# A change to a kernel

A Trainium2 kernel in raw Bass. Each change is traced through the code before it is run; then its result is given, and at the end why.

## The inputs

From the reference program:

~~~python
D_MODEL = 1024
BATCH = 1
SEQ = 256
DEPTH = 2
CHUNK = 64
Q_BLOCK = 128
N_MIXERS = 3
EPS = 1e-6
RET_HEADS = 4
RET_DK = D_MODEL
RET_DV = 2 * D_MODEL
RET_HK = RET_DK // RET_HEADS
RET_HV = RET_DV // RET_HEADS
RET_IN = 2 * RET_DK + 2 * RET_DV
ROPE_BASE = 10000.0
FOX_HEADS = 16
FOX_HD = 64
FOX_W = FOX_HEADS * FOX_HD
FOX_IN = 4 * FOX_W + FOX_HEADS
FOX_FORGET_BIAS = 2.0
GLA_HEADS = 4
GLA_DK = D_MODEL // 2
GLA_DV = D_MODEL
GLA_HK = GLA_DK // GLA_HEADS
GLA_HV = GLA_DV // GLA_HEADS
GLA_RANK = 16
GLA_TAU = 16.0
GLA_IN = 2 * GLA_DK + 2 * GLA_DV + GLA_RANK
MAX_POS_OFFSET = 100000
DEEPNORM_ALPHA = (2.0 * DEPTH) ** 0.25
DEEPNORM_BETA = (8.0 * DEPTH) ** -0.25
LN_EPS = 1e-5
NEG_INF = -1e30
CONV_KERNEL = 31
SHORT_KERNEL = 3
NSA_HEADS = 16
NSA_KV_HEADS = 4
NSA_GROUP = NSA_HEADS // NSA_KV_HEADS
HEAD_DIM = D_MODEL // NSA_HEADS
CMP_BLOCK = 32
CMP_STRIDE = 16
SLC_BLOCK = 64
SLC_TOP_N = 16
SLC_FORCED_LOCAL = 2
FORCE_BONUS = 1e4
WINDOW = 512
NSA_QBLK = 64
def setup_inputs(seed=0):
    out = dict(first_inputs(seed))
    for name, value in second_inputs(seed + 1).items():
        if name != "x":
            out[name + "_2"] = value
    return out
def setup_inputs(seed=0):
    import zlib
    import numpy as np
    out = dict(_drawn_inputs(seed))
    spreads = {}
    factors = {'norm_g': 3.479,
     'fox_b_f': 3.172,
     'fox_q_gain': 8.0,
     'fox_k_gain': 8.0,
     'final_g': 48.484,
     'conf_b_dw_2': 36.952,
     'conf_ln_g_2': 93.876,
     'conf_ln_b_2': 109.505}
    for name, (base, spread) in spreads.items():
        noise = np.random.default_rng([zlib.crc32(name.encode()), seed]).standard_normal(out[name].shape)
        drawn = base * np.exp(spread * noise) if base else spread * noise
        out[name] = __import__('jax').numpy.asarray(drawn.astype(out[name].dtype))
    for name, factor in factors.items():
        out[name] = (out[name] * factor).astype(out[name].dtype)
    return out
~~~

## The kernel

This version passes the check below. Parts that the changes do not touch are left out, as marked.

~~~python
from contextlib import ExitStack
import numpy as np
import concourse.bass as bass
from concourse import mybir
F32 = mybir.dt.float32
I32 = mybir.dt.int32
ACT = mybir.ActivationFunctionType
ALU = mybir.AluOpType
AX = mybir.AxisListType
P = 128
D = 1024
KB = D // P
T = 256
NT = T // P
# ... lines 15 to 29 left out
LN_EPS = 1e-5
ALPHA = float((2.0 * 2) ** 0.25)
BIG = 1e30
RING = 3
UNITS = 4
MOD_BUFS = 5
COLS = 512
ROWS = 4
# ... lines 38 to 60 left out
    half = RHK // 2
# ... lines 62 to 85 left out
CHUNK_AT = {key: n for n, key in enumerate(PLAN)}
PRE = len(PLAN)
# ... lines 88 to 139 left out
BANK_AT = {(name, i): n for n, (name, i, _) in enumerate(BANKS)}
# ... lines 141 to 150 left out
def unit_counted(u):
    name, i = PLAN[u // 2]
    if name in OUT_BANKS:
        return (name, i + 1) in CHUNK_AT or (u % 2 == 0 and (name, i) != ("ffn_down", FB // ROWS))
# ... lines 155 to 157 left out
def unit_bank(u):
    name, i = PLAN[u // 2]
    if name in OUT_BANKS:
# ... lines 161 to 168 stand in the diff
        def sb(name, shape, dt=F32):
            return ctx.enter_context(nc.sbuf_tensor(name, shape, dt))
        def sem(name):
            return ctx.enter_context(nc.semaphore(name))
        ring = sb("ring", [P, RING, ROWS * D])
        F32R = mybir.dt.float32r
        units_at = nc.sbuf_base
        units = sb("units", [P, UNITS, 2, ROWS * D // 2], F32R)
# ... lines 177 to 206 left out
        stats = sb("stats", [P, NT, 2, 6])
        meanvar = sb("meanvar", [P, NT, 2])
# ... lines 209 to 214 left out
        def region(at, *shape):
            n = int(np.prod(shape))
            v = R[:, at:at + n]
            if len(shape) == 2:
                return v.rearrange("p (a b) -> p a b", a=shape[0])
            if len(shape) == 3:
                return v.rearrange("p (a b c) -> p a b c", a=shape[0], b=shape[1])
            return v
# ... lines 223 to 229 left out
        xn = region(0, NT, D)
# ... lines 231 to 239 left out
        acc = region(12288, 3 * D)
        decay = region(12288, RH, T)
        dec_p = region(13312, 2, 3 * P)
        half_rows = X[:, :].rearrange("p (a b) -> p a b", a=2)
        ruT = split_region(0, RV // P, T)
        y_tmp = region(8192, 2, 512)
        wf = region(7424, KB, FH)
        ncumT = X[0:FH, 0:T]
        xn1 = region(8192, NT, D)
        fq_tok, fk_tok = region(0, NT, D), region(2048, NT, D)
# ... lines 250 to 258 left out
        conf_n = region(4336, NT, D)
# ... lines 260 to 264 left out
        final_row = region(14336, D)
# ... lines 266 to 272 left out
        x5T = region(4096, KB, T)
# ... lines 274 to 286 left out
        weights_used = sem("weights_used")
# ... lines 288 to 298 left out
        rows_loaded = sem("rows_loaded")
        final_loaded = sem("final_loaded")
        decay_loaded = sem("decay_loaded")
        bank_filled = sem("bank_filled")
# ... lines 303 to 313 left out
        acc_clear = sem("acc_clear")
# ... lines 315 to 317 left out
        xn_ready = sem("xn_ready")
# ... lines 319 to 321 left out
        x_ready = sem("x_ready")
# ... lines 323 to 352 left out
        out_written = sem("out_written")
        vector_step = sem("vector_step")
# ... lines 355 to 373 left out
        def as_rows(flat, n):
            return flat.rearrange("p (r n) -> p r n", r=n)
# ... lines 376 to 381 left out
        def pre_load(n):
# ... lines 383 to 388 left out
            blocks = chunk_blocks(n)
            return as_rows(ring[:, s], ROWS)[:, 0:blocks, :], rows(ROW_SOURCES[name], ROWS * i, blocks)
        def unit_parts(n, half):
            size = ROWS * D // 2
            src = ring[:, n % RING, half * size:(half + 1) * size]
            dst = [units[:, (2 * n + half) % UNITS, i, :] for i in range(2)]
# ... lines 395 to 399 left out
        def used_units(n):
# ... lines 401 to 407 left out
            blocks = chunk_blocks(n)
# ... lines 409 to 422 left out
        def sweeps(eng, body, before=None):
# ... lines 424 to 435 left out
        block = ctx.enter_context(nc.Block())
        @block.sync
        def _(sp):
            def load_mod(n):
                k, half = n // 2, n % 2
                if n >= 2:
                    sp.wait_ge(mod_used, n - 1)
                sp.dma_start(mod_w[:, n % 2, :], t["mod_w"][1, k * P:(k + 1) * P, half * 1536:(half + 1) * 1536]
                             ).then_inc(mod_filled[n % 2], 16)
            for lo, src in ((V_C, t["c"]), (V_NORM, t["norm_g"]), (V_CB, t["conf_b_dw_2"]),
                            (V_CG, t["conf_ln_g_2"]), (V_CBETA, t["conf_ln_b_2"]),
                            (V_SC, t["sc_w_conv_2"][0]), (V_DW, t["conf_w_dw_2"][0])):
                sp.dma_start(vec_rows[lo:lo + src.shape[0], :], src).then_inc(vec_loaded, 16)
            sp.dma_start(const[:, :], t["const"]).then_inc(const_loaded, 16)
            for k in range(KB):
                if k >= MOD_BUFS:
                    sp.wait_ge(first_used, k - MOD_BUFS + 1)
                sp.dma_start(mod_first[:, k % MOD_BUFS, :], t["mod_w"][0, k * P:(k + 1) * P, :]
                             ).then_inc(first_filled[k % MOD_BUFS], 16)
            for n in range(PRE):
                if n >= RING:
                    sp.wait_ge(unit_ready, 2 * (n - RING) + 2)
                dst, src = pre_load(n)
                sp.dma_start(dst, src).then_inc(slot_filled[n % RING], 16)
# ... lines 460 to 462 left out
            def expert(e, q, more, number):
                for j in range(PER_EXPERT):
                    sp.wait_ge(unit_ready, e * (2 * PER_EXPERT) + 2 * (PRE + j - RING) + 2)
                    if j < 2 * PAIRS:
                        w = t["moe_w_gate_2"] if j % 2 == 0 else t["moe_w_up_2"]
                        src = w[0].rearrange("e (k p) n -> e p k n", p=P)[
                            bass.ds(e - number * NE, 1), :, :, (j // 2) * COLS:(j // 2 + 1) * COLS]
                        dst = as_cols(ring[:, (PRE + j) % RING], KB)
                    else:
                        r = (j - 2 * PAIRS) * ROWS
                        src = t["moe_w_down_2"][0].rearrange("e (r p) n -> e p r n", p=P)[
                            bass.ds(e - number * NE, 1), :, r:r + ROWS, :]
# ... lines 475 to 483 stand in the diff
            def take_bank(name, i):
                n = BANK_AT[name, i]
                if n >= NBANK:
                    who, count = emptied_by(n - NBANK)
                    pe.wait_ge(emptied[who], count)
                return psum[:, n % NBANK, :]
            def wait_emptied(name, i):
                who, count = emptied_by(BANK_AT[name, i])
                pe.wait_ge(emptied[who], count)
            def unit(n, half, view):
                pe.wait_ge(unit_ready, 2 * n + half + 1)
                return [view(units[:, (2 * n + half) % UNITS, i, :]) for i in range(2)]
            def product(dst, left, right, first, last):
# ... lines 497 to 512 stand in the diff
                for half in range(2):
                    w = unit(n, half, lambda a: as_cols(a, 4))
                    for tt in range(NT):
                        for k in range(4):
                            kk = 4 * half + k
                            left = [xr[:, h, kk, tt * P:(tt + 1) * P] for h in range(2)]
                            last = product(banks[tt], left, [a[:, k, :] for a in w], kk == 0, kk == KB - 1)
                        if half == 1:
                            last.then_inc(bank_filled, 1)
                    if half == 0:
                        last.then_inc(weights_used, 1)
            def feature_chunk(name, i):
                n = CHUNK_AT[name, i]
                w = [unit(n, half, lambda a: as_cols(a, 4)) for half in range(2)]
                for g in range(chunk_width(n) // (2 * P)):
                    b = take_bank(name, 2 * i + g)
                    for j in range(2):
                        c = slice((2 * g + j) * P, (2 * g + j + 1) * P)
                        for k in range(KB):
                            last = product(b[:, j * T:(j + 1) * T], [a[:, k % 4, c] for a in w[k // 4]],
                                           [xr[:, h, k, :] for h in range(2)], k == 0, k == KB - 1)
# ... lines 534 to 551 stand in the diff
            for k in range(KB):
                last = nc.tensor.transpose(b[:, k * NVEC:(k + 1) * NVEC], vec_rows[:, k * P:(k + 1) * P],
                                           ident[0:NVEC, 0:NVEC])
            last.then_inc(bank_filled, 1)
            def modulation_columns(i):
# ... lines 557 to 560 left out
                b = take_bank("mod_cols", i)
                for m in range(2 * KB):
                    last = mm(b[:, m:m + 1], acc[:, m * P:(m + 1) * P], ones[:, 0:1], start=True, stop=True)
                last.then_inc(bank_filled, 1)
            def modulation_gate(i):
                for half in range(2):
                    b = take_bank("mod_gate", 2 * i + half)
# ... lines 568 to 575 stand in the diff
                for c in range(2):
                    feature_chunk(name, c)
# ... lines 578 to 583 left out
            def ret_scores(h):
                b = take_bank("ret_s", h)
# ... lines 586 to 589 left out
                last.then_inc(bank_filled, 1)
# ... lines 591 to 593 left out
            for h in range(RH):
# ... lines 595 to 598 left out
                b = take_bank("ret_o", 2 * h)
                mm(b, p[:, 0:P], rv[:, 0, cols_h], start=True, stop=True).then_inc(bank_filled, 1)
                b = take_bank("ret_o", 2 * h + 1)
                mm(b, p[:, P:2 * P], rv[:, 0, cols_h], start=True, stop=False)
                mm(b, p[:, 2 * P:3 * P], rv[:, 1, cols_h], start=False, stop=True).then_inc(bank_filled, 1)
            for h in range(RH):
                pe.wait_ge(ret_u_ready, 2 * (h + 1))
                for g in range(2 * h, 2 * h + 2):
                    b = take_bank("ret_uT", g)
# ... lines 608 to 610 left out
                                                       rg[:, tt, (2 * g + j) * P:(2 * g + j + 1) * P], ident)
                    last.then_inc(bank_filled, 1)
# ... lines 613 to 620 stand in the diff
            for tt in range(NT):
                for k in range(KB):
# ... lines 623 to 625 left out
            last.then_inc(bank_filled, 1)
# ... lines 627 to 634 left out
            b = take_bank("fox_cum", 0)
# ... lines 636 to 640 left out
            mm(b[0:FH, 2 * P:3 * P], logf[:, 1, :], tri, start=False, stop=True).then_inc(bank_filled, 1)
# ... lines 642 to 645 left out
            def fox_scores(h):
# ... lines 647 to 653 left out
                last.then_inc(bank_filled, 1)
            def fox_turn(h):
                b = take_bank("fox_pT", h)
# ... lines 657 to 659 left out
                last.then_inc(bank_filled, 1)
            def fox_read(pair):
                b = take_bank("fox_o", pair)
# ... lines 663 to 668 left out
                last.then_inc(bank_filled, 1)
            wait_emptied("fox_kT", 3)
            for i in range(FH + 3):
# ... lines 672 to 674 left out
                    fox_turn(i - 2)
                if i >= 4 and i % 2 == 0:
# ... lines 677 to 684 stand in the diff
                feature_chunk("conf_a", c)
            wait_emptied("conf_a", 3)
            for k8 in range(CONV_BY_VECTOR, KB):
                b = take_bank("conf_taps", k8)
# ... lines 689 to 694 left out
                last.then_inc(bank_filled, 1)
            for g in range(4):
                tt, half = g // 2, g % 2
                b = take_bank("conf_cT", g)
                pe.wait_ge(conv_ready, 4 if half == 0 else CONV_BY_VECTOR)
                if half == 1:
                    wait_emptied("conf_taps", KB - 1)
# ... lines 702 to 729 stand in the diff
                for k in range(KB):
                    last = mm(b[:, tt * NE:(tt + 1) * NE], x5T[:, k, tt * P:(tt + 1) * P], w_router[:, k, :],
                              start=(k == 0), stop=(k == KB - 1))
            last.then_inc(bank_filled, 1)
            chosen = rt[:, 9]
            pe.wait_ge(mask_ready, 1)
            b = take_bank("rank", 0)
# ... lines 737 to 740 left out
            mm(b[:, 2 * NE:3 * NE], ones, chosen[:, 1, :], start=False, stop=True).then_inc(bank_filled, 1)
# ... lines 742 to 754 left out
            def wide_product(e, q, j):
# ... lines 756 to 759 left out
                for half in range(2):
# ... lines 761 to 764 left out
                    last.then_inc(weights_used if half == 0 else gu_filled, 1)
            def expert(e, q, more, number):
# ... lines 767 to 786 left out
                for k in range(EB):
# ... lines 788 to 801 left out
                    if k % 2 == 1 and k < EB - 1:
                        last.then_inc(weights_used, 1)
# ... lines 804 to 819 left out
        def _(act):
# ... lines 821 to 829 left out
            def bank(name, i):
                n = BANK_AT[name, i]
                act.wait_ge(bank_filled, n + 1)
# ... lines 833 to 835 left out
            def wait_emptied(name, i):
                who, count = emptied_by(BANK_AT[name, i])
                act.wait_ge(emptied[who], count)
            split = [0]
            def highs_until(n):
                for m in range(split[0], n + 1):
                    act.wait_ge(slot_filled[m % RING], 16 * (m // RING + 1))
                    parts = used_units(m)
                    for half, narrow in parts:
                        if 2 * m + half >= UNITS:
                            act.wait_ge(*released(2 * m + half - UNITS))
                        src, dst = unit_parts(m, half)
                        if narrow:
# ... lines 849 to 856 stand in the diff
            def high_affine(name):
# ... lines 858 to 864 left out
            def high_in(name, dst, n=4):
                for g in range(n):
                    nc.scalar.copy(dst[:, 2 * g:2 * g + 2, :], pairs(bank(name, g))).then_inc(bank_high, 1)
            act.wait_ge(x_loaded, 16)
            square_rows(xn)
# ... lines 870 to 873 left out
            act.wait_ge(ang_ready, 1)
# ... lines 875 to 883 stand in the diff
            wait_emptied("ret_k", RH - 1)
            for c in range(4):
# ... lines 886 to 888 left out
                highs_until(CHUNK_AT["ret_v", c] + 2)
            act.wait_ge(mod_used, 2 * KB)
            for c in range(4):
# ... lines 892 to 895 left out
                    act.dma_start(decay, t["decay"].rearrange("p (h n) -> p h n", h=RH)).then_inc(decay_loaded, 16)
# ... lines 897 to 904 stand in the diff
                for c in range(2):
# ... lines 906 to 912 left out
                    highs_until(CHUNK_AT[name, c] + 2)
# ... lines 914 to 918 left out
            for c in range(2):
# ... lines 920 to 922 left out
                highs_until(CHUNK_AT["fox_v", c] + 2)
            for c in range(2):
# ... lines 925 to 927 left out
                highs_until(CHUNK_AT["fox_g", c] + 2)
            for i in range(FH + 2):
                if i < FH:
                    act.wait_ge(logits_ready, i + 1)
                    if i >= 2:
                        act.wait_ge(bank_filled, BANK_AT["fox_pT", i - 2] + 1)
# ... lines 934 to 937 left out
                if i >= 2:
                    h = i - 2
                    if h >= 4:
# ... lines 941 to 953 stand in the diff
                at = V_DW + n % TAPS
# ... lines 955 to 959 left out
            high_in("x2T", xr[:, 0])
            highs_until(CHUNK_AT["fox_out", 1] + 2)
            for c in range(2):
# ... lines 963 to 965 left out
                highs_until(CHUNK_AT["conf_g", c] + 2)
                highs_until(CHUNK_AT["conf_a", c] + 2)
# ... lines 968 to 971 left out
            for n in range(DIAGS, DIAG_COUNT):
                before = n - DIAGS
                if before % TAPS == TAPS - 1:
                    act.wait_ge(bank_filled, BANK_AT["conf_taps", CONV_BY_VECTOR + before // TAPS] + 1)
# ... lines 976 to 982 left out
            for g in range(4):
                b = pairs(bank("conf_nT", g))
# ... lines 985 to 991 left out
                last.then_inc(emptied["A"], 1)
# ... lines 993 to 999 stand in the diff
                for i in range(2 * c, min(2 * c + 2, FB // 2)):
# ... lines 1001 to 1004 left out
                highs_until(CHUNK_AT["ffn_gate", c] + 2)
                highs_until(CHUNK_AT["ffn_up", c] + 2)
# ... lines 1007 to 1013 stand in the diff
            for c in range(2):
                for i in range(2):
                    nc.scalar.copy(sc_c[:, c, 2 * i:2 * i + 2, :], pairs(bank("sc_c", 2 * c + i))
                                   ).then_inc(emptied["A"], 1)
# ... lines 1018 to 1024 stand in the diff
            act.wait_ge(lg_ready, 1)
            nc.scalar.activation(rt[:, 11, :, 0], rt[:, 10, :, 0], ACT.Exp).then_inc(lg_exp, 1)
            act.wait_ge(emptied["D"], ALL_EMPTIED["D"])
            act.dma_start(out_g, t["ln_ffn_g_2"][1:2, :].to_broadcast([P, D])).then_inc(rows_loaded, 16)
            act.dma_start(out_b, t["ln_ffn_b_2"][1:2, :].to_broadcast([P, D])).then_inc(rows_loaded, 16)
# ... lines 1030 to 1072 left out
        def _(pool):
# ... lines 1074 to 1076 left out
            for n, name in enumerate(ROOTS):
                if name in ("rms0", "ret0"):
                    i = int(name == "ret0")
                    if i == 0:
                        pool.wait_ge(acc_clear, i + 1)
                        pool.dma_start(acc[0:1, :], t["mod_b"][i:i + 1, :]).then_inc(acc_seeded, 16)
# ... lines 1083 to 1086 left out
                if name == "rms0":
                    pool.wait_ge(acc_clear, 2)
                    pool.dma_start(acc[0:1, :], t["mod_b"][1:2, :]).then_inc(acc_seeded, 16)
        @block.vector
        def _(dve):
            v = nc.vector
            steps = [0]
            def step(ins):
                steps[0] += 1
                ins.then_inc(vector_step, 1)
                dve.wait_ge(vector_step, steps[0])
            def bank(name, i):
                n = BANK_AT[name, i]
                dve.wait_ge(bank_filled, n + 1)
# ... lines 1101 to 1103 left out
            def wait_emptied(name, i):
                who, count = emptied_by(BANK_AT[name, i])
                dve.wait_ge(emptied[who], count)
# ... lines 1107 to 1109 left out
            def lows_until(n):
                for m in range(split[0], n + 1):
                    parts = used_units(m)
                    for half, narrow in parts:
                        dve.wait_ge(unit_high, 2 * m + half + 3 - len(parts))
                        src, dst = unit_parts(m, half)
                        if narrow:
                            src, dst = narrow(src), [narrow(d) for d in dst]
                        low(dst[1], src, dst[0]).then_inc(unit_ready, 3 - len(parts))
                split[0] = max(split[0], n + 1)
# ... lines 1120 to 1125 left out
            def ask_root(name, src, scale, eps):
                n = ROOTS.index(name)
                w = ROOT_WIDTH.get(name, NT)
                v.tensor_scalar(root_in[:, n % 2, 0:w], src, scale, eps, ALU.mult, ALU.add).then_inc(root_asked, 1)
            def root(name):
                n = ROOTS.index(name)
                dve.wait_ge(root_ready, n + 1)
                return root_out[:, n % 2, :]
            def angles():
# ... lines 1135 to 1139 left out
                step(v.tensor_scalar(ang[:, 2, :], ang[:, 1, :], float(1 / (2 * np.pi)), magic, ALU.mult, ALU.add))
                step(v.tensor_scalar(ang[:, 2, :], ang[:, 2, :], magic, None, ALU.subtract))
# ... lines 1142 to 1144 left out
                for c in (c1, c2, c3):
                    step(v.scalar_tensor_tensor(ang[:, 1, :], ang[:, 2, :], -c, ang[:, 1, :], ALU.mult, ALU.add))
                top = 3.1415925
                step(v.tensor_scalar(ang[:, 4, :], ang[:, 1, :], float(np.pi / 2), None, ALU.add))
                step(v.tensor_scalar(ang[:, 5, :], ang[:, 4, :], float(np.pi), float(-2 * np.pi), ALU.is_gt, ALU.mult))
# ... lines 1150 to 1159 stand in the diff
                    dve.wait_ge(c_ready, 1)
                else:
                    dve.wait_ge(first_used, k)
                dve.wait_ge(first_filled[k % MOD_BUFS], 16 * (k // MOD_BUFS + 1))
                v.scalar_tensor_tensor(acc, mod_first[:, k % MOD_BUFS, :], c_act[:, k:k + 1], acc, ALU.mult, ALU.add
                                       ).then_inc(first_used, 1)
            def modulation(n):
# ... lines 1167 to 1170 left out
                a = acc[:, half * 1536:(half + 1) * 1536]
                if n >= 2:
                    dve.wait_ge(mod_used, n - 1)
                v.scalar_tensor_tensor(a, mod_w[:, half, :], c_act[:, k:k + 1], a, ALU.mult, ALU.add
                                       ).then_inc(mod_used, 1)
            def normalise(name, n, dst):
                dve.wait_ge(sumsq_ready, n)
# ... lines 1178 to 1185 stand in the diff
                v.tensor_copy(in_shift[:, :], b[:, 0:KB]).then_inc(emptied["D"], 1)
                wait_emptied("mod_cols", i)
            def low_affine(name):
                for g in range(4):
# ... lines 1190 to 1192 left out
                    for j in range(2):
                        k = 2 * g + j
                        last = v.tensor_scalar(a[:, j, :], b[:, j, :], in_scale[:, k:k + 1], in_shift[:, k:k + 1],
                                               ALU.mult, ALU.add)
# ... lines 1197 to 1203 left out
            def gated_residual(name):
                for i in range(4):
                    xi = x[:, i // 2, (i % 2) * 512:(i % 2 + 1) * 512]
# ... lines 1207 to 1213 stand in the diff
            for k in range(KB):
                modulation_first(k)
# ... lines 1216 to 1226 stand in the diff
                    b = pairs(bank(name, h))
                    c2 = cos.unsqueeze(1).to_broadcast([P, 2, T])
# ... lines 1229 to 1231 left out
                    v.tensor_tensor(dst[:, 2 * h, :], rot[:, 0, 0, :], rot[:, 1, 1, :], ALU.subtract)
                    v.tensor_tensor(dst[:, 2 * h + 1, :], rot[:, 1, 0, :], rot[:, 0, 1, :], ALU.add
                                    ).then_inc(emptied["D"], 1)
                    wait_emptied(name, h)
                    if h % 2 == 1:
                        n = CHUNK_AT[name, h // 2]
                        lows_until(n + 2)
                        for m in mod_steps(n):
                            modulation(m)
            for c in range(4):
                n = CHUNK_AT["ret_v", c]
                lows_until(n + 2)
# ... lines 1244 to 1249 left out
            def ret_decay(h):
# ... lines 1251 to 1253 left out
                if h >= 2:
                    dve.wait_ge(bank_filled, BANK_AT["ret_o", 2 * (h - 2) + 1] + 1)
# ... lines 1256 to 1260 left out
            for h in range(RH):
# ... lines 1262 to 1272 left out
                for tt in range(NT):
                    v.tensor_scalar(half_rows[:, tt, :], b[tt], meanvar[:, tt, 0:1], r[:, tt:tt + 1],
                                    ALU.subtract, ALU.mult).then_inc(emptied["D"], 1)
# ... lines 1276 to 1293 left out
            v.tensor_tensor(f3, f3, b[:, :, 1, :], ALU.add).then_inc(emptied["D"], 1)
# ... lines 1295 to 1298 left out
            def unit_heads(name, key, dst, s):
                for i in range(4):
# ... lines 1301 to 1304 left out
                    v.tensor_reduce(head_sq[:, n % 2, :], fsq[:, n % 2, :].rearrange("p (h d) -> p h d", d=FD),
                                    AX.X, ALU.add).then_inc(fox_sq_used, 1)
# ... lines 1307 to 1316 left out
            v.scalar_tensor_tensor(logf[:, :, :].rearrange("p t h -> p (t h)"), f, 0.0, logf_t[:, 1, :],
                                   ALU.min, ALU.subtract).then_inc(logf_ready, 1)
# ... lines 1319 to 1331 left out
            for i in range(FH + 3):
# ... lines 1333 to 1353 left out
                if i >= 4 and i % 2 == 0:
                    g = (i - 4) // 2
                    u = fgT[:, g, :]
                    step(v.tensor_tensor(u, bank("fox_o", g)[:, 0:T], u, ALU.mult))
                    step(v.tensor_copy(fuT[0][:, g, :], u))
                    low(fuT[1][:, g, :], u, fuT[0][:, g, :]).then_inc(emptied["D"], 1)
            lows_until(CHUNK_AT["fox_out", 1] + 1)
            gated_residual("fox_y")
            dve.wait_ge(sumsq_ready, 3)
            ask_root("final", sumsq[:, :], 1.0, RMS_EPS)
# ... lines 1364 to 1372 stand in the diff
            v.tensor_scalar(vec[:, :, V_DW:V_DW + TAPS], vec[:, :, V_DW:V_DW + TAPS], 0.5, None, ALU.mult
# ... lines 1374 to 1376 left out
            def tap(i, k):
                if k == 0:
                    ins = v.tensor_scalar(conv[:, i, :], u_pad[:, i, 0:T], vec[:, i, V_DW:V_DW + 1],
                                          vec[:, i, V_CB:V_CB + 1], ALU.mult, ALU.add)
                else:
                    dve.wait_ge(vector_step, chain[i])
                    ins = v.scalar_tensor_tensor(conv[:, i, :], u_pad[:, i, k:k + T], vec[:, i, V_DW + k:V_DW + k + 1],
                                                 conv[:, i, :], ALU.mult, ALU.add)
# ... lines 1385 to 1391 left out
            for c in range(2):
                lows_until(CHUNK_AT["conf_g", c] + 2)
                for g in range(2 * c, 2 * c + 2):
                    wait_emptied("conf_g", g)
                    v.scalar_tensor_tensor(u_pad[:, 2 * g:2 * g + 2, TAPS - 1:], half_gate[:, c, 2 * (g % 2):2 * (g % 2) + 2, :],
                                           1.0, pairs(bank("conf_a", g)), ALU.add, ALU.mult).then_inc(emptied["D"], 1)
# ... lines 1398 to 1416 left out
            ask_root("conf", meanvar[:, :, 1], 1.0, LN_EPS)
            r = root("conf")
            for tt in range(NT):
                for half in range(2):
                    v.tensor_scalar(conf_n[:, tt, half * 512:(half + 1) * 512], bank("conf_cT", 2 * tt + half),
                                    meanvar[:, tt, 0:1], r[:, tt:tt + 1], ALU.subtract, ALU.mult
# ... lines 1423 to 1427 left out
            lows_until(CHUNK_AT["conf_out", 1] + 1)
            def layer_norm(name, n, y, z, g_row=rows_gb[:, 0, :], b_row=rows_gb[:, 1, :]):
                for tt in range(NT):
                    for half in range(2):
                        hs = slice(half * 512, (half + 1) * 512)
                        src, tell = y(tt, half)
                        ins = v.scalar_tensor_tensor(z[:, tt, hs], x[:, tt, hs], ALPHA, src, ALU.mult, ALU.add)
                        if tell is None:
                            step(ins)
                        else:
# ... lines 1438 to 1459 stand in the diff
                    return bank(name, i), (emptied["D"], emptied_by(BANK_AT[name, i])[1])
                return y
            layer_norm("mix0", 1, from_banks("conf_y"), region(8448, NT, D))
            low_in("x3T", xr_parts)
            lows_until(CHUNK_AT["conf_out", 1] + 2)
            for c in range(6):
                lows_until(CHUNK_AT["ffn_gate", c] + 2)
# ... lines 1467 to 1474 left out
                lows_until(CHUNK_AT["ffn_up", c] + 2)
            lows_until(CHUNK_AT["ffn_down", 5] + 1)
            layer_norm("ffn0", 2, from_banks("ffn_y"), region(0, NT, D))
            low_in("x4T", xr_parts)
            lows_until(CHUNK_AT["ffn_down", 5] + 2)
# ... lines 1480 to 1521 left out
            v.tensor_tensor(rt[:, CH], rt[:, OH1], rt[:, OH2], ALU.add).then_inc(mask_ready, 1)
            v.tensor_tensor(rt[:, DIF, :, 0], rt[:, E, :, 0], rt[:, M, :, 0], ALU.subtract).then_inc(lg_ready, 1)
# ... lines 1524 to 1548 left out
            def low_unit(e, q, j):
                for half in range(2):
                    dve.wait_ge(unit_high, e * (2 * PER_EXPERT) + 2 * (PRE + j) + half + 1)
                    dst, src = expert_unit_parts(q, j, half, 1)
                    low(dst, src, expert_unit_parts(q, j, half, 0)[0]).then_inc(unit_ready, 1)
# ... lines 1554 to 1603 left out
            def start_second():
                v.tensor_scalar(slot_of[:, :, :], slot_of[:, :, :], float(P), None, ALU.subtract).then_inc(over_done, 1)
# ... lines 1606 to 1637 left out
~~~

## The check

Each version is built for the chip and then run in the instruction-level simulator with its race detector on. The run must end, and the outputs must be finite and agree with the reference within bounds. A version can fail by a data race, a semaphore race, a deadlock, NaN or inf, wrong values, a read of memory that it has not written, or a refusal by the build. The simulator fills memory that was never written with NaN and refuses most reads of bytes that still belong to an earlier tile.

## Change 1, to the kernel above

~~~diff
--- before.py
+++ after.py
@@ -161,8 +161,10 @@
         return BANK_AT[OUT_BANKS[name], 3]
     return BANK_AT[name, min(2 * i + 1, FB // 2 - 1) if name.startswith("ffn") else 2 * i + 1]
 ROOTS = (["rms0"] + [f"ret{h}" for h in range(RH)] + ["rms1"] + [f"fq{i}" for i in range(4)]
-         + [f"fk{i}" for i in range(4)] + ["final", "conf", "mix0", "ffn0", "mix1", "out"])
-ROOT_WIDTH = {**{f"fq{i}": 8 for i in range(4)}, **{f"fk{i}": 8 for i in range(4)}}
+         + [f"fk{i}" for i in range(4)] + ["final", "conf"]
+         + [f"{name}{tt}" for name in ("mix0_", "ffn0_", "mix1_", "out_") for tt in range(NT)])
+ROOT_WIDTH = {**{f"fq{i}": 8 for i in range(4)}, **{f"fk{i}": 8 for i in range(4)},
+              **{name: 1 for name in ROOTS if "_" in name}}
 def build(nc, t, out):
     ctx = ExitStack()
     with ctx:
@@ -475,9 +477,10 @@
                         dst = as_rows(ring[:, (PRE + j) % RING], ROWS)
                     sp.dma_start(dst, src.rearrange("o p k n -> (o p) k n")).then_inc(slot_filled[(PRE + j) % RING], 16)
             sweeps(sp, expert)
-            sp.wait_ge(x_ready, 5)
-            sp.dma_start(out[0].rearrange("(t p) d -> p t d", p=P), x[:, :, :]).then_inc(out_written, 16)
-            sp.wait_ge(out_written, 16)
+            for tt in range(NT):
+                sp.wait_ge(x_ready, 4 * NT + tt + 1)
+                sp.dma_start(out[0, tt * P:(tt + 1) * P, :], x[:, tt, :]).then_inc(out_written, 16)
+            sp.wait_ge(out_written, NT * 16)
         @block.tensor
         def _(pe):
             mm = nc.tensor.matmul
@@ -497,16 +500,17 @@
                 mm(dst, left[0], right[0], start=first, stop=False)
                 mm(dst, left[0], right[1], start=False, stop=False)
                 return mm(dst, left[1], right[0], start=False, stop=last)
-            def transpose_in(name, src, n=4):
-                for g in range(n):
-                    b = take_bank(name, g)
-                    for j in range(2):
-                        for tt in range(NT):
-                            last = nc.tensor.transpose(b[:, j * T + tt * P:j * T + (tt + 1) * P],
+            def transpose_in(name, src, ready=None):
+                banks = [take_bank(name, g) for g in range(4)]
+                for tt in range(NT):
+                    if ready is not None:
+                        ready(tt)
+                    for g in range(4):
+                        for j in range(2):
+                            last = nc.tensor.transpose(banks[g][:, j * T + tt * P:j * T + (tt + 1) * P],
                                                        src[:, tt, (2 * g + j) * P:(2 * g + j + 1) * P], ident)
-                    last.then_inc(bank_filled, 1)
-            def both(a, *index):
-                return [a[:, i][index] for i in range(2)]
+                        if tt == NT - 1:
+                            last.then_inc(bank_filled, 1)
             def token_chunk(name, i):
                 n = CHUNK_AT[name, i]
                 banks = [take_bank(name, NT * i + tt) for tt in range(NT)]
@@ -534,18 +538,28 @@
                     last.then_inc(bank_filled, 1)
             def out_product(name, src, blocks):
                 banks = [take_bank(OUT_BANKS[name], i) for i in range(4)]
-                for k in range(blocks):
-                    n, half = CHUNK_AT[name, k // ROWS], k % ROWS // 2
+                def block(k, tt, w):
+                    for c in range(2):
+                        last = product(banks[2 * tt + c], [a[:, k, tt * P:(tt + 1) * P] for a in src],
+                                       [a[:, k % 2, c * 512:(c + 1) * 512] for a in w], k == 0, k == blocks - 1)
+                        if k == blocks - 1:
+                            last.then_inc(bank_filled, 1)
+                    return last
+                def weights(k):
+                    return unit(CHUNK_AT[name, k // ROWS], k % ROWS // 2, lambda a: as_rows(a, 2))
+                for k in range(blocks - 4):
                     if k % 2 == 0:
-                        w = unit(n, half, lambda a: as_rows(a, 2))
+                        w = weights(k)
                     for tt in range(NT):
-                        for c in range(2):
-                            last = product(banks[2 * tt + c], [a[:, k, tt * P:(tt + 1) * P] for a in src],
-                                           [a[:, k % 2, c * 512:(c + 1) * 512] for a in w], k == 0, k == blocks - 1)
-                            if k == blocks - 1:
-                                last.then_inc(bank_filled, 1)
-                    if k % 2 == 1 and k < blocks - 1:
+                        last = block(k, tt, w)
+                    if k % 2 == 1:
                         last.then_inc(weights_used, 1)
+                w = [weights(blocks - 4), weights(blocks - 2)]
+                for tt in range(NT):
+                    for k in range(blocks - 4, blocks):
+                        last = block(k, tt, w[(k - blocks + 4) // 2])
+                        if tt == NT - 1 and k == blocks - 3:
+                            last.then_inc(weights_used, 1)
             pe.wait_ge(const_loaded, 16)
             pe.wait_ge(vec_loaded, 7 * 16)
             b = take_bank("vecs", 0)
@@ -568,8 +582,7 @@
                     mm(b, ones, acc[:, 2 * D + half * 512:2 * D + (half + 1) * 512], start=True, stop=True
                        ).then_inc(bank_filled, 1)
             modulation_columns(0)
-            pe.wait_ge(xn_ready, 1)
-            transpose_in("x0T", xn)
+            transpose_in("x0T", xn, lambda tt: pe.wait_ge(xn_ready, tt + 1))
             modulation_gate(0)
             wait_emptied("x0T", 3)
             for name in ("ret_q", "ret_k"):
@@ -613,8 +626,7 @@
             wait_emptied("ret_uT", 7)
             out_product("ret_out", ruT, RV // P)
             modulation_gate(1)
-            pe.wait_ge(xn_ready, 2)
-            transpose_in("x1T", xn1)
+            transpose_in("x1T", xn1, lambda tt: pe.wait_ge(xn_ready, NT + tt + 1))
             wait_emptied("x1T", 3)
             b = take_bank("fox_f", 0)
             pe.wait_ge(wf_ready, 2)
@@ -677,8 +689,7 @@
                     fox_read((i - 4) // 2)
             wait_emptied("fox_o", KB - 1)
             out_product("fox_out", fuT, KB)
-            pe.wait_ge(x_ready, 1)
-            transpose_in("x2T", x)
+            transpose_in("x2T", x, lambda tt: pe.wait_ge(x_ready, NT * 0 + tt + 1))
             wait_emptied("x2T", 3)
             for c in range(2):
                 feature_chunk("conf_g", c)
@@ -702,28 +713,24 @@
                 for j in range(4):
                     last = nc.tensor.transpose(b[:, j * P:(j + 1) * P], conv[:, 4 * half + j, tt * P:(tt + 1) * P], ident)
                 last.then_inc(bank_filled, 1)
-            wait_emptied("conf_cT", 3)
-            transpose_in("conf_nT", conf_n)
+            transpose_in("conf_nT", conf_n, lambda tt: wait_emptied("conf_cT", 2 * tt + 1))
             pe.wait_ge(conf_low, 4)
             out_product("conf_out", conf_uT, KB)
-            pe.wait_ge(x_ready, 2)
-            transpose_in("x3T", x)
+            transpose_in("x3T", x, lambda tt: pe.wait_ge(x_ready, NT * 1 + tt + 1))
             wait_emptied("x3T", 3)
             for c in range(6):
                 feature_chunk("ffn_gate", c)
                 feature_chunk("ffn_up", c)
             pe.wait_ge(ffn_low, FB // 2)
             out_product("ffn_down", ffn_h, FB)
-            pe.wait_ge(x_ready, 3)
-            transpose_in("x4T", x)
+            transpose_in("x4T", x, lambda tt: pe.wait_ge(x_ready, NT * 2 + tt + 1))
             wait_emptied("x4T", 3)
             for c in range(2):
                 for name in ("sc_c", "sc_h", "sc_b"):
                     feature_chunk(name, c)
             pe.wait_ge(sc_low, 4)
             out_product("sc_out", sc_uT, KB)
-            pe.wait_ge(x_ready, 4)
-            transpose_in("x5T", x)
+            transpose_in("x5T", x, lambda tt: pe.wait_ge(x_ready, NT * 3 + tt + 1))
             wait_emptied("x5T", 3)
             b = take_bank("route", 0)
             for tt in range(NT):
@@ -849,8 +856,10 @@
                             src, dst = narrow(src), [narrow(d) for d in dst]
                         nc.scalar.copy(dst[0], src).then_inc(unit_high, 3 - len(parts))
                 split[0] = max(split[0], n + 1)
-            def square_rows(junk):
+            def square_rows(junk, ready=None):
                 for tt in range(NT):
+                    if ready is not None:
+                        ready(tt)
                     last = nc.scalar.activation(junk[:, tt, :], x[:, tt, :], ACT.Square, scale=float(D) ** -0.5,
                                                 accum_out=sumsq[:, tt:tt + 1])
                 last.then_inc(sumsq_ready, 1)
@@ -875,9 +884,10 @@
             nc.scalar.activation(cos, ang[:, 4, :], ACT.Sin)
             nc.scalar.activation(sin, ang[:, 3, :], ACT.Sin).then_inc(trig_ready, 1)
             act.wait_ge(first_used, KB)
-            highs_until(1)
+            highs_until(0)
             wait_emptied("mod_cols", 0)
             high_affine("x0T")
+            highs_until(1)
             for name in ("ret_q", "ret_k"):
                 for c in range(2):
                     highs_until(CHUNK_AT[name, c] + 2)
@@ -897,8 +907,7 @@
                 highs_until(CHUNK_AT["ret_g", c] + 2)
             high_in("ret_uT", ruT[0], 8)
             highs_until(CHUNK_AT["ret_out", 3] + 1)
-            wait_emptied("ret_y", 3)
-            square_rows(xn1)
+            square_rows(xn1, lambda tt: wait_emptied("ret_y", 2 * tt + 1))
             high_affine("x1T")
             highs_until(CHUNK_AT["ret_out", 3] + 2)
             for s, name in enumerate(("fox_q", "fox_k")):
@@ -941,13 +950,13 @@
                         act.wait_ge(bank_filled, BANK_AT["fox_o", (h - 4) // 2] + 1)
                     nc.scalar.copy(probT[:, h % 4, :], bank("fox_pT", h)[:, 0:3 * P]).then_inc(emptied["A"], 1)
             highs_until(CHUNK_AT["fox_out", 1] + 1)
-            wait_emptied("fox_y", 3)
+            wait_emptied("fox_o", KB - 1)
             act.dma_start(final_row, t["final_g"].to_broadcast([P, D])).then_inc(final_loaded, 16)
-            square_rows(xn1)
+            square_rows(xn1, lambda tt: wait_emptied("fox_y", 2 * tt + 1))
             def load_rows(g, b):
                 act.dma_start(rows_gb[:, 0, :], g.to_broadcast([P, D])).then_inc(rows_loaded, 16)
                 act.dma_start(rows_gb[:, 1, :], b.to_broadcast([P, D])).then_inc(rows_loaded, 16)
-            act.wait_ge(x_ready, 1)
+            act.wait_ge(x_ready, NT * 1)
             load_rows(t["ln_mix_g_2"][0:1, :], t["ln_mix_b_2"][0:1, :])
             DIAG_COUNT = (KB - CONV_BY_VECTOR) * TAPS
             def diagonal(n):
@@ -993,7 +1002,7 @@
                 wait_emptied("conf_nT", g)
                 nc.scalar.copy(conf_uT[0][:, 2 * g:2 * g + 2, :], tmp).then_inc(conf_high, 1)
             highs_until(CHUNK_AT["conf_out", 1] + 1)
-            act.wait_ge(x_ready, 2)
+            act.wait_ge(x_ready, NT * 2)
             high_in("x3T", xr[:, 0])
             highs_until(CHUNK_AT["conf_out", 1] + 2)
             for c in range(6):
@@ -1007,7 +1016,7 @@
             wait_emptied("ffn_up", FB // 2 - 1)
             load_rows(t["ln_ffn_g_2"][0:1, :], t["ln_ffn_b_2"][0:1, :])
             highs_until(CHUNK_AT["ffn_down", 5] + 1)
-            act.wait_ge(x_ready, 3)
+            act.wait_ge(x_ready, NT * 3)
             load_rows(t["ln_mix_g_2"][1:2, :], t["ln_mix_b_2"][1:2, :])
             high_in("x4T", xr[:, 0])
             highs_until(CHUNK_AT["ffn_down", 5] + 2)
@@ -1018,7 +1027,7 @@
                 for name in ("sc_c", "sc_h", "sc_b"):
                     highs_until(CHUNK_AT[name, c] + 2)
             highs_until(CHUNK_AT["sc_out", 1] + 1)
-            act.wait_ge(x_ready, 4)
+            act.wait_ge(x_ready, NT * 4)
             for g in range(4):
                 nc.scalar.copy(x5T[:, 2 * g:2 * g + 2, :], pairs(bank("x5T", g))).then_inc(emptied["A"], 1)
             highs_until(CHUNK_AT["sc_out", 1] + 2)
@@ -1150,10 +1159,9 @@
                 step(v.tensor_tensor(ang[:, 5, :], ang[:, 5, :], ang[:, 4, :], ALU.add))
                 step(v.tensor_scalar(ang[:, 4, :], ang[:, 5, :], top, -top, ALU.min, ALU.max))
                 v.tensor_scalar(ang[:, 3, :], ang[:, 1, :], top, -top, ALU.min, ALU.max).then_inc(ang_ready, 1)
+            v.memset(acc, 0.0).then_inc(acc_clear, 1)
             v.tensor_copy(vec[:, :, :].rearrange("p k n -> p (k n)"), bank("vecs", 0)[:, 0:KB * NVEC]
                           ).then_inc(emptied["D"], 1)
-            def clear_acc():
-                v.memset(acc, 0.0).then_inc(acc_clear, 1)
             def modulation_first(k):
                 if k == 0:
                     dve.wait_ge(acc_seeded, 16)
@@ -1178,8 +1186,7 @@
                 ask_root(name, sumsq[:, :], 1.0, RMS_EPS)
                 r = root(name)
                 for tt in range(NT):
-                    last = v.tensor_scalar(dst[:, tt, :], x[:, tt, :], r[:, tt:tt + 1], None, ALU.mult)
-                last.then_inc(xn_ready, 1)
+                    v.tensor_scalar(dst[:, tt, :], x[:, tt, :], r[:, tt:tt + 1], None, ALU.mult).then_inc(xn_ready, 1)
             def input_affine(i):
                 b = bank("mod_cols", i)
                 v.scalar_tensor_tensor(in_scale[:, :], b[:, KB:2 * KB], 1.0, vec[:, :, V_NORM + i], ALU.add, ALU.mult)
@@ -1207,7 +1214,6 @@
                     step(v.tensor_tensor(y_tmp[:, i % 2, :], bank(name, i), gate[:, (i % 2) * 512:(i % 2 + 1) * 512],
                                          ALU.mult))
                     v.tensor_tensor(xi, xi, y_tmp[:, i % 2, :], ALU.add).then_inc(emptied["D"], 1)
-            clear_acc()
             wait_emptied("vecs", 0)
             normalise("rms0", 1, xn)
             angles()
@@ -1216,11 +1222,12 @@
             dve.wait_ge(wf_ready, 1)
             v.tensor_tensor(wf_r[:, :, FH:2 * FH], wf[:, :, :], wf_r[:, :, 0:FH].bitcast(F32), ALU.subtract
                             ).then_inc(wf_ready, 1)
+            lows_until(0)
             input_affine(0)
             low_affine("x0T")
             lows_until(1)
             gate_row(0)
-            clear_acc()
+            v.memset(acc, 0.0).then_inc(acc_clear, 1)
             dve.wait_ge(trig_ready, 1)
             for name, dst in (("ret_q", rq), ("ret_k", rk)):
                 for h in range(RH):
@@ -1364,9 +1371,9 @@
             r = root("final")
             dve.wait_ge(final_loaded, 16)
             for tt in range(NT):
-                last = v.scalar_tensor_tensor(x[:, tt, :], x[:, tt, :], r[:, tt:tt + 1], final_row, ALU.mult, ALU.mult)
-            last.then_inc(x_ready, 1)
-            dve.wait_ge(x_ready, 1)
+                v.scalar_tensor_tensor(x[:, tt, :], x[:, tt, :], r[:, tt:tt + 1], final_row, ALU.mult, ALU.mult
+                                       ).then_inc(x_ready, 1)
+            dve.wait_ge(x_ready, NT)
             low_in("x2T", xr_parts)
             lows_until(CHUNK_AT["fox_out", 1] + 2)
             step(v.memset(u_pad[:, :, 0:TAPS - 1], 0.0))
@@ -1438,22 +1445,15 @@
                             ins.then_inc(tell[0], 1)
                             dve.wait_ge(tell[0], tell[1])
                         last = v.bn_stats(stats[:, tt, half, :], z[:, tt, hs])
-                step(last)
-                for tt in range(NT):
-                    last = v.bn_aggr(meanvar[:, tt, :], stats[:, tt, :, :].rearrange("p a b -> p (a b)"))
-                step(last)
-                ask_root(name, meanvar[:, :, 1], 1.0, LN_EPS)
-                r = root(name)
-                for tt in range(NT):
-                    step(v.tensor_scalar(z[:, tt, :], z[:, tt, :], meanvar[:, tt, 0:1], r[:, tt:tt + 1],
-                                         ALU.subtract, ALU.mult))
-                dve.wait_ge(rows_loaded, 32 * n)
-                for tt in range(NT):
-                    step(v.tensor_tensor(z[:, tt, :], z[:, tt, :], g_row, ALU.mult))
-                for tt in range(NT):
-                    last = v.tensor_tensor(x[:, tt, :], z[:, tt, :], b_row, ALU.add)
-                last.then_inc(x_ready, 1)
-                dve.wait_ge(x_ready, n + 1)
+                    step(last)
+                    step(v.bn_aggr(meanvar[:, tt, :], stats[:, tt, :, :].rearrange("p a b -> p (a b)")))
+                    ask_root(f"{name}_{tt}", meanvar[:, tt, 1:2], 1.0, LN_EPS)
+                    if tt == 0:
+                        dve.wait_ge(rows_loaded, 32 * n)
+                    step(v.scalar_tensor_tensor(z[:, tt, :], z[:, tt, :], meanvar[:, tt, 0:1], g_row, ALU.subtract, ALU.mult))
+                    r = root(f"{name}_{tt}")
+                    v.scalar_tensor_tensor(x[:, tt, :], z[:, tt, :], r[:, 0:1], b_row, ALU.mult, ALU.add).then_inc(x_ready, 1)
+                dve.wait_ge(x_ready, NT * (n + 1))
             def from_banks(name):
                 def y(tt, half):
                     i = 2 * tt + half
~~~

### Trace

1. Hunks in order.
- ROOTS/ROOT_WIDTH: "mix0", "ffn0", "mix1", "out" become per-token-tile roots of width 1.
- sync: output stored per tt, waiting x_ready 9 and 10.
- transpose_in: all four banks taken first, tt outermost, `ready(tt)` callback; `both` removed.
- out_product: last four blocks run per tt, with two units held.
- tensor waits: xn_ready and x_ready thresholds per tt; conf_nT waits on conf_cT 1 and 3.
- ScalarE: `square_rows` with `ready`; highs_until(0) and (1) split; final_row load waits fox_o; x_ready multiples of NT.
- VectorE: acc memset moved before the vecs copy; xn_ready per tt; `lows_until(0)` added; x_ready per tt; layer_norm per tt with fused ops.

2. ROOTS comprehension. ROOT_WIDTH uses `name for name in ROOTS if "_" in name`. Names with "_": mix0_0, mix0_1, ffn0_0 and so on; "rms0", "ret0", "fq0", "final", "conf" have none. The count is 1+4+1+4+4+2+8=24. The inner comprehension in ROOTS nests name, then tt: mix0_0, mix0_1, ffn0_0. layer_norm asks in that order. The Pool loop is `for n, name in enumerate(ROOTS)`; its body uses left-out lines 1083 to 1086, presumably with ROOT_WIDTH. Slots are n % 2. "final" is 14, "conf" 15, mix0_0 16, mix0_1 17. Does a new ask overwrite root_in slot n%2 in use? Ask 18 follows root 17 having been waited for, which implies Pool had processed 16. root_out slot 0 is rewritten by Pool at n=18 while VectorE may still be reading r of n=16? The read of 16 (the x write) precedes ask 18 in program order, and between them stand `step` waits and `dve.wait_ge(x_ready, NT*(n+1))`, so that read is complete. For mix0_1 ask 17 uses slot 1, last used by conf 15, long complete. This closes.

3. Does ask_root's input order hold? `step(v.bn_aggr(...))` waits for completion, then tensor_scalar reads `meanvar[:, tt, 1:2]`, shape [P,1], into `root_in[:, n % 2, 0:1]`. Shapes match. `root(...)` returns `root_out[:, n%2, :]`, and `r[:, 0:1]` is the written column if Pool writes 0:w from ROOT_WIDTH. The fq roots use width 8 by the same map, so a width 1 follows it.

4. Does bn_stats read completed z? With `tell` given, `ins.then_inc(tell[0],1)` then `dve.wait_ge(tell[0], tell[1])`, with tell[1] = emptied_by(bank). For the "out" layer norm `tell` can be None, and step is used. Emission order inside `for tt` is half 0 then half 1, unchanged, so the D counts stay in bank order. `step(last)` covers bn_stats of half 1; is half 0's bn_stats also complete? Half 0's bn_stats precedes half 1's z write, whose completion is awaited before half 1's bn_stats. VectorE is a strict FIFO, and the old code had the same shape of cover: four bn_stats ended by one step. A single step on the last instruction orders earlier in-order completions of that engine. Closed.

5. Fused arithmetic: (z - mean)*g, then *r + b. The original: (z-mean)*r*g+b. Equal. `scalar_tensor_tensor` operand: in0 z, scalar [P,1] mean, in1 g_row [P, D], all SBUF. `rows_loaded` is awaited at tt == 0 only, before g_row; b_row is covered by the same 32*n. n for layer_norms is 1..4 and load_rows adds 32 each: 32, 64, 96, 128. In-place z output with z input was already done.

6. rows_gb reload hazard. ScalarE loads the next rows after `act.wait_ge(x_ready, NT * 1)` (final complete), first load. Second load: `wait_emptied("ffn_up", FB//2 - 1)`, after mix0. Third: `x_ready, NT*3` = 6: final 2, mix0 2 (4), ffn0 2 (6). Fourth layer: x_ready NT*4 = 8 gates x5T, after mix1. The out rows go to out_g/out_b, loaded after `emptied["D"]` all, unchanged. ffn0 complete is 6, so b_row's last reader has finished. Closed.

7. x_ready totals: final 2, mix0 4, ffn0 6, mix1 8, out 10. Output waits `4*NT + tt + 1` = 9, 10. Correct. TensorE: x2T 1,2; x3T 3,4; x4T 5,6; x5T 7,8. ScalarE's `act.wait_ge(x_ready, NT*2)` before x3T bank reads matches. DVE waits NT*(n+1): n=1 gives 4. Does "out" pass n=4? `4*NT+..` demands the fifth; the call is left out, and old x_ready 5 = n+1 agrees. Are other x_ready waits hidden? ScalarE's printed ones were all updated; the omitted lines are unchanged by the diff and are not guessed at.

8. x written per tile while others read. In mix0, tt=0 writes x[:,0] and TensorE transposes x[:,0] while VectorE then works on x[:,1]: disjoint. Then the next reads. Does VectorE rewrite x[:,0] before TensorE finishes? The next layer norm needs banks after x3T products. Final: `x[:, tt] ` in place; ScalarE square_rows reads x[:, tt], awaited via sumsq_ready 3, whose inc rides on the last activation. Good.

9. PSUM conflict: transpose_in takes four banks then fills tt=0 into all four, with bank_filled only at tt=1, per g in order. bank_filled counts still rise in bank order. take_bank(name, 3) waits the emptying of bank n-NBANK. With eight banks, the four before belong to the preceding OUT_BANKS (four), and x3T's four are those taken before them. While waiting in `ready(1)`, no cycle arises, unless take_bank of g=3 depends on the consumer of g=0. For x0T: banks precede: vecs, mod_cols(0), then x0T four: 6, so no reuse if NBANK is 8. For x1T: taken after modulation_gate(1) (two banks), ret_y four, modulation_columns(1) somewhere: the distance 8 reaches ret_uT or earlier banks, already emptied by `wait_emptied("ret_uT", 7)`. conf_nT: previous four conf_cT, before them conf_taps. Now `wait_emptied("conf_cT", 3)` is moved into ready. take_bank needs conf_taps or earlier banks, awaited by TensorE's own flow. Closed as acyclic.

10. conf_nT: VectorE writes `conf_n[:, tt, half]` with an increment for bank conf_cT 2*tt+half (emptied). ready(tt) waits for 2*tt+1, thus both halves of tt by in-order D counts. conf_n tile tt=1 is written while tile 0 is read: disjoint. Closed by the increment in the normalising line.

11. out_product. For blocks=8: loop k 0..3, w fetched at 0 and 2, weights_used at 1, 3. Then two units are held, per tt k=4..7; weights_used at tt=1, k=5. The last unit counts through other means (bank_filled), see unit_counted/unit_bank. The old counts: k odd and < blocks-1: 1, 3, 5. New: 1, 3, 5. Same. For ret_out blocks 16: chunk 3 is k 12..15, both units in the same chunk. FB/ROWS: ffn_down's final chunk 5, so FB is perhaps 22 (2*11; `("ffn_down", FB // ROWS)` is the partial chunk index 5, FB=22). Then weights(18) is chunk 4 half 1, and weights(20) chunk 5 half 0. unit_counted: chunk 4 has a chunk 5 after it, so both halves counted; chunk 5 half 0 not counted. Inc at k=19: one. Loop k 0..17: incs at 1..17: 9; total 10 = units k=0..19. Good. But the partial unit (n=5): `unit_ready` waits 2n+half+1, and lows increments by 3-len(parts)=2 for one part: reaches ≥ 2n+1. Fine.

12. Deadlock: holding two units needs the second ready before the first is released. UNITS is 4, slots (2n+half)%4. Units U and U+1 in distinct slots; U+1's slot was U-3's, released at that product. For chunk-partial ffn, chunk 4 half 1 = unit index 9 and chunk 5 half 0 = 10 relative: adjacent. But does ScalarE produce the last unit before blocking on something needing out_product's end? Calls: `highs_until(CHUNK_AT["fox_out",1]+1)` comes before the x_ready waits; covers both. The old code needed the last unit as well before bank_filled. VectorE likewise `lows_until(... + 1)` before gated_residual. highs +1 runs one chunk beyond: unit waits for released(U-4+...). Chunk +1 units are U+2 and U+3 (where U+1 is the last): they need U-2 and U-1 released. With U, U+1 held the units U-2 and U-1 are already released by k=blocks-5. In the old code same needs. For ffn_down, +1 chunk after the partial one: the skip of half 1 means indices: chunk 5 half 0 = 10, next 12, 13, needing 8 and 9 released; 9 is the k=18,19 unit, now released only at tt=1, k=19. That inc requires unit 10 ready. Is unit 10 produced before ScalarE blocks on 13? Order m: 5's half 0 first, then 12, 13. Yes; lows too, for VectorE waits unit_high for 12/13 only after 10. And release at tt=1,k=19 waits on nothing more than banks. No cycle.

13. Banks: in out_product, banks 0 and 1 finish at tt=0, k=last, banks 2 and 3 at tt=1. bank_filled order 0,1,2,3 holds. While VectorE reads banks 0/1, TensorE writes banks 2/3: different banks. For unit_bank users, `BANK_AT[OUT_BANKS[name], 3]` is the last. Good.

14. ret_y: square_rows(xn1, lambda: wait_emptied("ret_y", 2*tt+1)). The junk is xn1, region(8192, NT, D), words 8192 to 10239. `y_tmp = region(8192, 2, 512)` is words 8192 to 9215. gated_residual writes y_tmp[:, i % 2] for i = 2, 3 (tt=1) after emptied for i=0,1. ScalarE at tt=0 waits ret_y bank 1 emptied, then writes junk `xn1[:, 0, :]` = words 8192 to 9215, exactly y_tmp. At that time VectorE is writing y_tmp for i=2 and reading it in `v.tensor_tensor(xi, xi, y_tmp[:, i % 2, :], ALU.add)`. Nothing orders the two; ScalarE's write needs only emptied from i=1, and VectorE proceeds to i=2 without waiting for ScalarE. Are both regions of the same R? `region` slices R[:, at:at+n] with the same `at` 8192. This is a real overlap.

15. Test for a closing line: does VectorE's i=2 wait on something after ScalarE's square? bank("ret_y", 2) waits bank_filled from TensorE only. TensorE's tt=1 blocks wait weights already held. No. The old `wait_emptied("ret_y", 3)` ordered every y_tmp use before the junk write; it is removed. The fox_y call `square_rows(xn1, lambda tt: wait_emptied("fox_y", 2*tt+1))` has the same overlap.

16. Could the y_tmp value be corrupted? If the square lands between product and add, x would be wrong, but the race detector flags unordered accesses first. VectorE writes y_tmp i=2 as the bank fills at tt=1's end, four blocks of matmuls later, so timing may keep values right in places; the order is still absent.

17. Remaining: acc memset moved before the vecs copy: acc at 12288 to 15359; acc_clear 1 and 2 in the same order. `final_row` region 14336 to 15359: load now waits fox_o KB-1 instead of fox_y 3; users there other than acc may be left out. highs_until(0) then x0T: units 0 and 1 suffice, lows_until(0) matches.

18. Forecast: the out-of-order junk write over y_tmp is unordered on every schedule, first met at the ret_out residual. No deadlock or build refusal precedes it. The data race is expected.

Verdict before the run: it fails with a data race (chance of passing: 6 in 100).

### Result

The version failed with a data race.

~~~text
RaceCondition: Single-core race (core 0)
WRITE(R_51) without proper synchronization with prior op WRITE(R_51) which is Activation instruction #82, but this WRITE is only synchronized with Activation instructions through #81.
Prior Instruction I-11857 : ACT Activation wait:S[bank_emptied_by_vector]>=39 out=[dt.float32@R_51_set+8192:[[15360, 128], [1, 1024]], dt.float32@sumsq_set:[[2, 128], [1, 1]]] in=[dt.float32@x_set:[[2048, 128], [1, 1024]], 0, 0.03125, 0] func=ActivationFunctionType.Square 
Current Instruction I-14681 : DVE TensorTensor wait:S[bank_filled]>=56 out=[dt.float32@R_51_set+8192:[[15360, 128], [1, 512]]] in=[dt.float32@psum_set+3584:[[4096, 128], [1, 512]], dt.float32@gate_set:[[1024, 128], [1, 512]]] op=AluOpType.mult  update:S[vector_step]++1
~~~

## Trying a fix

Step 14 found it: Activation #82, waiting for `bank_emptied_by_vector` 39, writes 1024 words at `R_51_set+8192`; the DVE product waiting for `bank_filled` 56 writes 512 there. Both early junk writes, `ret_y` and `fox_y`, must wait for bank 3, the last `y_tmp` use. This needs no free region.

~~~diff
--- before.py
+++ after.py
@@ -908,5 +908,6 @@
             high_in("ret_uT", ruT[0], 8)
             highs_until(CHUNK_AT["ret_out", 3] + 1)
-            square_rows(xn1, lambda tt: wait_emptied("ret_y", 2 * tt + 1))
+            wait_emptied("ret_y", 3)
+            square_rows(xn1)
             high_affine("x1T")
             highs_until(CHUNK_AT["ret_out", 3] + 2)
@@ -953,5 +954,6 @@
             wait_emptied("fox_o", KB - 1)
             act.dma_start(final_row, t["final_g"].to_broadcast([P, D])).then_inc(final_loaded, 16)
-            square_rows(xn1, lambda tt: wait_emptied("fox_y", 2 * tt + 1))
+            wait_emptied("fox_y", 3)
+            square_rows(xn1)
             def load_rows(g, b):
                 act.dma_start(rows_gb[:, 0, :], g.to_broadcast([P, D])).then_inc(rows_loaded, 16)
~~~

The increment for bank 3 rides on the last addition that reads `y_tmp`, so both junk writes follow every use of it. No count changes, and VectorE reaches that increment without needing the squares, so no cycle arises. What remains is a second fault that this stop hid: the earlier load of `final_row`, whose region may still be in use by left-out lines, or the split layer norm. The per-tile transposes and norms stay, and a pass is more likely than not. Chance of passing: 80 in 100.

The patched version passed the check.

The run confirms that no race is left on these words, in the simulator only, as nothing ran on a chip. The patch cures the fault. It gives up the overlap of the first tile's Square with the second tile's residual, after `ret_y` and `fox_y` alike. "must wait for bank 3" is too strong: a `y_tmp` outside `xn1` would also do, if left-out lines leave such words free. Neither hunk was tested alone.

## Why change 1 failed

The rule comes from the Trainium skill's overview: engines run in parallel, and unsynced access to the same memory is a real hazard. A junk output counts as such an access. Before the change, the waits for bank 3 of `ret_y` and of `fox_y` each put every use of `y_tmp` in that residual before the first Square that follows it. On a chip the output could be wrong, as a Square landing between the product and the add corrupts `x`.

The trace in hindsight. The forecast was right, and steps 14 and 15 decided it.

Step 9 is false in "the distance 8 reaches ret_uT or earlier banks". In TensorE's order ret_y (4) and mod_gate (2) precede x1T, so its third and fourth banks reach ret_y 0 and 1. Their emptying does not need x1T, so there is still no cycle. Step 5 is off in "load_rows adds 32 each" for the fourth layer norm: that 32 comes from the `out_g` and `out_b` loads, and the totals hold.

Left-out lines or guesses carried the Pool loop's width in step 2, the last layer_norm call in step 7, the tap bank count in step 9, FB in step 11 and who used final_row's words in step 17.

The failing run stopped before it could report the fox_y overlap that step 15 names. The patched version restores the wait there too, and its pass shows no second fault, neither over the earlier load of `final_row` nor in the split layer norm.

To carry over. When a wait for the last of several steps is relaxed to one per tile, check every scratch region that the later steps still use against whatever the released engine writes, junk outputs included, by word range.
